# A change to a kernel

A Trainium2 kernel in raw Bass. Each change is traced through the code before it is run; then its result is given, and at the end why.

## The inputs

From the reference program:

~~~python
D_MODEL = 2048
BATCH = 1
SEQ = 256
DEPTH = 1
DEC_BATCH = 1
DEC_SEQ = 64
PAST_LEN = 512
CHUNK = 64
D_MIX = D_MODEL
GM_WIDTH = D_MIX // 2
GM_HEADS = 8
GM_HEAD_DIM = GM_WIDTH // GM_HEADS
GM_CHUNK = 128
M_WIDTH = D_MIX - GM_WIDTH
M_HEAD_DIM = 64
M_HEADS = M_WIDTH // M_HEAD_DIM
M_GROUPS = 4
M_STATE = 128
M_CONV = 4
CONV_DIM = M_WIDTH + 2 * M_GROUPS * M_STATE
SSD_CHUNK = CHUNK
IN_DIM = 2 * GM_WIDTH + M_WIDTH + CONV_DIM + M_HEADS
SPLITS = (GM_WIDTH, 2 * GM_WIDTH, 2 * GM_WIDTH + M_WIDTH, 2 * GM_WIDTH + M_WIDTH + CONV_DIM)
N_EGROUPS = 4
EXPERTS_PER_GROUP = 4
N_EXPERTS = N_EGROUPS * EXPERTS_PER_GROUP
TOP_K_INNER = 2
D_EXPERT = 512
N_MOD = 6
EPS = 1e-6
kernel_name = "hymba_gmlp_ssd_hmoe_stream_step"
~~~

The reference program's inputs, by name, type and shape:

~~~text
x_prompt: float32 [1, 256, 2048]
x_sample: float32 [1, 64, 2048]
state_ssm: float32 [1, 1, 16, 64, 128]
state_conv: float32 [1, 1, 3, 2048]
c_prompt: float32 [1, 2048]
c_sample: float32 [1, 2048]
norm1_g: float32 [1, 2048]
norm2_g: float32 [1, 2048]
w_ada: float32 [1, 2048, 12288]
b_ada: float32 [1, 12288]
w_in: float32 [1, 2048, 5136]
gm_ln_g: float32 [1, 1024]
gm_ln_b: float32 [1, 1024]
gm_w_s: float32 [1, 8, 128, 128]
gm_b_s: float32 [1, 8, 128]
conv_w: float32 [1, 4, 2048]
conv_b: float32 [1, 2048]
dt_bias: float32 [1, 16]
a_log: float32 [1, 16]
d_skip: float32 [1, 16]
mnorm_g: float32 [1, 1024]
w_out: float32 [1, 2048, 2048]
w_router_group: float32 [1, 2048, 4]
b_router_group: float32 [1, 4]
w_router_expert: float32 [1, 2048, 16]
b_router_expert: float32 [1, 16]
w_gate: float32 [1, 16, 2048, 512]
w_up: float32 [1, 16, 2048, 512]
w_down: float32 [1, 16, 512, 2048]
final_norm_g: float32 [2048]
~~~

## The kernel

This version passes the check below. Parts that the changes do not touch are left out, as marked.

~~~python
from contextlib import ExitStack
import concourse.bass as bass
from concourse import mybir
from concourse.alu_op_type import AluOpType as ALU
F32 = mybir.dt.float32
I32 = mybir.dt.int32
U32 = mybir.dt.uint32
ACT = mybir.ActivationFunctionType
AX = mybir.AxisListType
P = 128
D = 2048
KT = D // P
SEQ, DEC = 256, 64
TOK = SEQ + DEC
NT = [128, 128, 64]
OFF = [0, 128, 256]
STREAM = [0, 0, 1]
# ... lines 18 to 25 left out
N = 512
HALF = N // 2
FE = 512
NE = 16
# ... lines 30 to 36 stand in the diff
        self.i = self.per = self.base = None
    def loop(self, i, per):
        self.i, self.per, self.base = i, per, self.n
    def end(self, rounds):
        assert self.n == self.base + self.per, (self.n - self.base)
        self.n = self.base + self.per * rounds
        self.i = None
# ... lines 44 to 47 left out
def trunk(nc, x_prompt, x_sample, state_ssm, state_conv, c_prompt, c_sample, norm1_g, norm2_g, w_ada, b_ada,
# ... lines 49 to 52 left out
    with ctx:
        def sem(name):
            return ctx.enter_context(nc.semaphore(name))
        TOTAL = 53200
        arena = ctx.enter_context(nc.sbuf_tensor("arena", [P, TOTAL], F32))
        ptr = [0]
        def at(off, *dims):
            size = 1
            for d in dims:
                size *= d
            assert off + size <= TOTAL
            v = arena[:, off:off + size]
            if len(dims) == 2:
                v = v.rearrange("p (a b) -> p a b", a=dims[0])
            if len(dims) == 3:
                v = v.rearrange("p (a b c) -> p a b c", a=dims[0], b=dims[1])
            return v
        def take(*dims):
            size = 1
            for d in dims:
                size *= d
            off = ptr[0]
            ptr[0] += size
            return at(off, *dims)
        SLOT = 4096
        W0, W1, A0, A1, E0, E1 = range(6)
        ptr[0] = 4 * SLOT
        ident, upper, after, before, ones, iota = (take(P) for _ in range(6))
        cT = take(KT, 32)
        craw = take(2, KT)
        modrow = take(2, N)
        wdt = take(KT, HEADS)
        wr = take(KT, 20)
# ... lines 86 to 90 left out
        bada = take(6, KT)
        gn = take(2, KT)
        modp = take(2, 2, KT)
        modq = take(4, 2, KT)
# ... lines 95 to 98 left out
        st = take(96)
# ... lines 100 to 105 left out
        SA = R1 + 6144
# ... lines 107 to 111 left out
        MX = SA + 4608
        mixT = at(MX, 16, TOK)
        csto = at(MX, D)
        HT = MX + 5120
        hT = at(HT, KT, TOK)
# ... lines 117 to 127 left out
        WT = at(TE + 4096, 8, P)
        END = TE + 5120
# ... lines 130 to 138 stand in the diff
        slot_off = [0, SLOT, 2 * SLOT, 3 * SLOT, EB, EB + SLOT]
        slots_ada = [at(o, 2, D) for o in slot_off]
        slots_w = [at(o, 8, N) for o in slot_off]
        yrow = at(0, 6, D)
        Xe, XeT, Ye = at(HT, D), at(HT + 2048, KT, P), at(HT + 4096, D)
# ... lines 144 to 147 left out
        top1, top2, mask, gsel, prod = (take(3, NE) for _ in range(5))
        pay = take(3, COLS, 4)
        lg = take(3, 20)
# ... lines 151 to 163 stand in the diff
        slot_in = [sem(f"slot{k}_in") for k in range(6)]
        slot_used = [sem(f"slot{k}_used") for k in range(6)]
        x_in = [sem(f"x{j}_in") for j in range(3)]
        cond_in, rows_in, gmraw_in, straw_in, small_in = map(sem, ("cond_in", "rows_in", "gmraw_in", "straw_in", "small_in"))
        consts, pe_consts, cT_clear, cT_ready = map(sem, ("consts", "pe_consts", "cT_clear", "cT_ready"))
# ... lines 169 to 175 stand in the diff
        sa_x, sa_s, xs_out, scm_out, xdt_ready = map(sem, ("sa_x", "sa_s", "xs_out", "scm_out", "xdt_ready"))
        ta_ready, seg, e_out, m_ready, ydiag, yoff, y_read = map(
            sem, ("ta_ready", "seg", "e_out", "m_ready", "ydiag", "yoff", "y_read"))
# ... lines 179 to 181 left out
        lng_in, v_out, v_cen, v_sq, v_var, v_std, vn_ready, gmv_stored = map(
            sem, ("lng_in", "v_out", "v_cen", "v_sq", "v_var", "v_std", "vn_ready", "gmv_stored"))
# ... lines 184 to 192 stand in the diff
            sem, ("Pm_ready", "info", "idx_ready", "Xe_in", "XTp", "XeT_v", "XeT_s"))
        sil_out, hid_ready, HTp, hidT_ready, Ye_v, Ye_s, iout_ready, scattered, routed = map(
# ... lines 195 to 203 stand in the diff
                 2: ["sa0"], 3: ["sb0"], 4: ["sc0"], 5: ["sd0"], 7: ["se0"], 8: ["sf0", "sa1"],
                 9: ["sb1"], 10: ["sc1"], 11: ["sd1"], 12: ["se1"], 13: ["sf1", "sa2"],
                 14: ["sb2"], 15: ["sc2"], 16: ["sd2"], 17: ["se2"], 18: ["sf2", "mf", "ln"], 19: ["so"],
# ... lines 207 to 212 stand in the diff
        def _(sp):
# ... lines 214 to 216 left out
            def ada(slot, m, k):
                sp.dma_start(slots_ada[slot], w_ada_v[:, 2 * k:2 * k + 2, bass.ds(m * D, D)]).then_inc(slot_in[slot], 16)
# ... lines 219 to 270 left out
            sp.wait_ge(gmv_stored, 16)
            def expert(e, i):
# ... lines 273 to 278 stand in the diff
                    else:
                        w = w_gate if kind == "g" else w_up
                        src = w[0, bass.ds(e, 1)].rearrange("e (p t) n -> p (e t) n", t=KT)[:, 8 * half:8 * half + 8, :]
                        dst = slots_w[s]
# ... lines 283 to 287 left out
            passes = sp.value_load(nit[0:1, 0:1].bitcast(I32), min_val=1, max_val=PASSES)
# ... lines 289 to 293 left out
            ye_rows = ye_d.rearrange("(r h) (k n) -> r h k n", h=2, k=2)
            for j in range(3):
                for c in range(2):
# ... lines 297 to 303 stand in the diff
                sp.wait_ge(out_ready, j + 1)
                sp.dma_start(dst, x1[0:n, j, :]).then_inc(stored, 16)
            sp.wait_ge(stored, 48)
        @block.gpsimd
        def _(pool):
# ... lines 309 to 332 left out
            pool.dma_start(wdt, w_in[0].rearrange("(p t) n -> p t n", t=KT)[:, :, DT0:DT0 + HEADS]).then_inc(small_in, 16)
            pool.dma_start(wrg, w_router_group[0].rearrange("(p t) n -> p t n", t=KT)).then_inc(small_in, 16)
# ... lines 335 to 342 stand in the diff
                    pool.wait_ge(xin_out, 8 * i + (k + 2))
                    pool.tensor_copy(cst[:, bass.ds(c, 1), 0:3], xin[:, bass.ds(c, 1), SEQ:SEQ + 3])
                    pool.tensor_copy(cst[:, bass.ds(c, 1), 3:6], xin[:, bass.ds(c, 1), CW - 3:CW]).then_inc(raw_saved, 1)
# ... lines 346 to 353 stand in the diff
            pool.dma_start(lng[:, 0, :], gm_ln_g[0].partition_broadcast(P)).then_inc(lng_in, 16)
# ... lines 355 to 368 left out
            pool.wait_ge(slot_used[W1], 14)
            pool.wait_ge(gm_ready, 6)
# ... lines 371 to 419 stand in the diff
                act.activation(cT[:, :, b], craw[:, b, :], ACT.Silu).then_inc(cT_ready, 1)
            for j in range(3):
# ... lines 422 to 426 left out
                    act.wait_ge(ssq, j)
# ... lines 428 to 451 stand in the diff
                    if c == 0:
# ... lines 453 to 541 left out
            for n in range(4, 10):
                for quarter in range(4):
                    if quarter == 3:
# ... lines 545 to 565 stand in the diff
                    act.activation(h2T[:, 4 * q:4 * q + 4, OFF[j]:OFF[j] + NT[j]],
                                   PB[k % 4][:, :].rearrange("p (c l) -> p c l", c=4)[:, :, 0:NT[j]], ACT.Copy).then_inc(h2T_s, 1)
            act.wait_ge(gexp_in, 1)
            act.activation(gw, gw, ACT.Exp).then_inc(gexp, 1)
# ... lines 570 to 586 stand in the diff
                    i = NE * p + e
                    act.wait_ge(slot_used[E1], i + 1)
# ... lines 589 to 601 left out
        def _(pe):
            mm, tr = nc.tensor.matmul, nc.tensor.transpose
            def arrived(slot, uses):
                pe.wait_ge(slot_in[slot], 16 * uses)
            def ada(slot, t0):
                for t in (t0, t0 + 1):
                    for j in range(4):
                        last = mm(PB[7][32 * j:32 * j + 32, :], lhsT=cT[:, t, :], rhs=slots_ada[slot][:, t - t0, j * N:j * N + N],
                                  start=(t == 0), stop=(t == KT - 1))
                last.then_inc(slot_used[slot], 1)
            def tiles(banks, xT_, t, w, start, stop):
                for j in range(2):
                    mm(banks[j][:, :], lhsT=xT_[:, t, OFF[j]:OFF[j] + P], rhs=w, start=start, stop=stop)
                for k in range(2):
                    last = mm(banks[2][DEC * k:DEC * k + DEC, 0:HALF], lhsT=xT_[:, t, SEQ:TOK], rhs=w[:, HALF * k:HALF * k + HALF],
# ... lines 617 to 627 stand in the diff
                    if t == 0:
                        pe.wait_ge(xn, j + 1)
                    if t >= 4 and j == 0:
                        pe.wait_ge((hT_v, hT_s)[t % 2], (t - 4) // 2 + 1)
# ... lines 632 to 637 stand in the diff
            tr(PB[0][:, P:P + 16], rows16[0:16, :], ident[0:16, 0:16]).then_inc(rowsT, 1)
# ... lines 639 to 645 left out
            pe.wait_ge(hT_s, 7)
            for c in range(8):
# ... lines 648 to 654 stand in the diff
                for c in range(2):
                    pe.wait_ge(xin_out, 8 * i + (4 * c + 1))
                    if c == 0:
# ... lines 658 to 663 stand in the diff
                                          start=(half == 0 and t == 0), stop=(half == 1 and t == 7))
                        last.then_inc(slot_used[slot], 1)
# ... lines 666 to 817 left out
            with pe.Fori(0, 2) as i:
                for c, (sa, sb, na, nb) in enumerate(((A0, A1, 21, 21), (W0, W1, 15, 15))):
                    pe.wait_ge(outp_read, 6 * i + (3 * c + 1))
                    for half, slot, uses in ((0, sa, na), (1, sb, nb)):
                        arrived(slot, i + uses)
                        if half == 1 or c == 1:
                            pe.wait_ge(gT_out, 6)
# ... lines 825 to 850 stand in the diff
                    mm(PB[6][:, 16 * j:16 * j + 16], lhsT=before if k == j else ones, rhs=mask[:, k, :], start=(k == 0), stop=(k == j))
# ... lines 852 to 859 stand in the diff
                    last = mm(PB[7][:, 0:4], lhsT=Pm[:, j, :], rhs=pay[:, j, bass.ds(e, 1), :] if not isinstance(e, int) else pay[:, j, e, :],
                              start=(j == 0), stop=(j == 2))
                last.then_inc(info, 1)
# ... lines 863 to 869 left out
            def expert(i, few):
# ... lines 871 to 886 left out
# ... lines 887 to 892 stand in the diff
                for slot, t0 in ((W0, 0), (W1, 2)):
                    arrived(slot, i + 17)
                    for t in range(t0, t0 + 2):
                        for c in range(4):
# ... lines 897 to 901 left out
                            else:
                                last = mm(PB[2 + c // 2 + 2 * (c % 2)][:, :], lhsT=hidT[:, P * t:P * t + P], rhs=w,
                                          start=(t == 0), stop=(t == 3))
# ... lines 905 to 914 stand in the diff
# ... lines 915 to 920 left out
        def _(dve):
            V = nc.vector
            step = Steps(dve, dve_step)
            def col(k, n=1, r=P):
                return st[0:r, k:k + n]
# ... lines 926 to 945 left out
            for k in range(2):
                dve.wait_ge(gmT, k + 1)
                V.tensor_tensor(WT[:, 4 * k:4 * k + 4, :], PB[1 + k][:, :].rearrange("p (h t) -> p h t", h=4),
                                upper.unsqueeze(1).to_broadcast([P, 4, P]), ALU.mult).then_inc(gm_out_v, 1)
# ... lines 950 to 967 stand in the diff
                    t = bass.ds(8 * i + k, 1)
# ... lines 969 to 1116 left out
            for n in range(4, 10):
                for quarter in range(4):
# ... lines 1119 to 1131 stand in the diff
                        n = NT[j]
                        cols = bass.ds(1024 * i + N * c, N)
# ... lines 1134 to 1136 left out
                        else:
                            for h in range(2):
                                q = slice(DEC * h, DEC * h + DEC)
                                last = V.tensor_tensor(tmp[0:n, HALF * h:HALF * h + HALF], PB[4 * c + j][q, 0:HALF],
# ... lines 1141 to 1186 stand in the diff
# ... lines 1187 to 1220 left out
            def c16(a):
                return a.to_broadcast([P, 3, NE])
# ... lines 1223 to 1252 stand in the diff
                V.scalar_tensor_tensor(slotno, fold, small[:, one(i)], iota, ALU.mult, ALU.add).then_inc(slotno_ready, 1)
                dve.wait_ge(slotno_ready, i + 1)
                for j in range(3):
                    last = V.tensor_scalar(Pm[:, j, :], slotno, rk[:, j, one(i)], None, ALU.is_equal)
# ... lines 1257 to 1298 stand in the diff
                V.tensor_tensor(x1[0:n, j, :], x1[0:n, j, :], r0, ALU.add).then_inc(xf_ready, 1)
# ... lines 1300 to 1328 left out
~~~

## The check

Each version is built for the chip and then run in the instruction-level simulator with its race detector on. The run must end, and the outputs must be finite and agree with the reference within bounds. A version can fail by a data race, a semaphore race, a deadlock, NaN or inf, wrong values, a read of memory that it has not written, or a refusal by the build. The simulator fills memory that was never written with NaN and refuses most reads of bytes that still belong to an earlier tile.

## Change 1, to the kernel above

~~~diff
--- before.py
+++ after.py
@@ -30,7 +30,7 @@
 EPS = 1e-6
 OOB = 4096
 PASSES = 3
-COLS = PASSES * NE + 2
+COLS = PASSES * NE + 3
 class Steps:
     def __init__(self, eng, sem):
         self.eng, self.sem, self.n = eng, sem, 0
@@ -130,9 +130,10 @@
         stout = at(SA, 16, P)
         x1 = at(R1, 3, D)
         g1b = at(SA, 2, D)
-        h2p = at(SA, 2, D)
+        sq4 = at(SA + 4096, N)
         h2T = mixT
         s2b, a2b = at(HT, 2, D), at(HT + 4096, 2, D)
+        h2p = [at(SA, D), at(SA + 2048, D), at(SLOT, D)]
         tmp = modrow[:, 0, :]
         EB = VB
         assert EB + 2 * SLOT == END
@@ -151,13 +152,13 @@
         gw, goh, eoh1, eoh2, ein, eq, w4 = (take(3, 4) for _ in range(7))
         rt = take(3, 8)
         rk = take(3, COLS)
-        gtab, itab, iin, iout, nit, tokm = take(COLS), take(COLS), take(1), take(2), take(2), take(3)
+        gtab, itab, iin, iout, nit, tokm = take(COLS), take(COLS), take(1), take(1), take(2), take(3)
         small, small_pe = take(COLS), take(COLS)
-        in_add, out_add, half_add = take(COLS), take(COLS), take(COLS)
+        out_mul, out_add = take(COLS), take(COLS)
         hi, fold = take(1), take(P)
         assert ptr[0] <= MX, ptr[0]
         PB = [ctx.enter_context(nc.psum_tensor(f"bank{i}", [P, N], F32)) for i in range(8)]
-        mod_d = nc.dram_tensor("mod_rows", (6, 2, D), F32).ap()
+        mod_d = nc.dram_tensor("mod_rows", (4, 2, D), F32).ap()
         modf_d = nc.dram_tensor("mod_final", (4, 2, D), F32).ap()
         h2_d = nc.dram_tensor("h2_rows", (TOK, D), F32).ap()
         ye_d = nc.dram_tensor("expert_rows", (4 * TOK, D // 2), F32).ap()
@@ -169,7 +170,8 @@
         ssq, var, std, xn = map(sem, ("ssq", "var", "std", "xn"))
         xT, hT_v, hT_s = map(sem, ("xT", "hT_v", "hT_s"))
         rowsT, rows_out, gmT, gm_out_v, stTp, st_out = map(sem, ("rowsT", "rows_out", "gmT", "gm_out_v", "stTp", "st_out"))
-        modrow_out, mod_stored, modp_in, h1_ready = map(sem, ("modrow_out", "mod_stored", "modp_in", "h1_ready"))
+        modrow_out, mod_stored, modT, mod_ready, h1_v, h1_s = map(
+            sem, ("modrow_out", "mod_stored", "modT", "mod_ready", "h1_v", "h1_s"))
         xin_out, raw_saved, conv_acc, conv_silu, pads = map(sem, ("xin_out", "raw_saved", "conv_acc", "conv_silu", "pads"))
         dtp, dt_read, adt_ready, cum, cum_out, spe = map(sem, ("dtp", "dt_read", "adt_ready", "cum", "cum_out", "spe"))
         cs_t, cs_out, cs_stored = map(sem, ("cs_t", "cs_out", "cs_stored"))
@@ -184,9 +186,10 @@
         mixp, mix_read, u_out, gm_ready, gT, gT_out = map(sem, ("mixp", "mix_read", "u_out", "gm_ready", "gT", "gT_out"))
         modq_in, modf_ready, modf_stored, g1_in, s2_in, xr_in = map(
             sem, ("modq_in", "modf_ready", "modf_stored", "g1_in", "s2_in", "xr_in"))
-        outp_read, x1_ready, ssq2, var2, std2, h2_ready, h2_stored = map(
-            sem, ("outp_read", "x1_ready", "ssq2", "var2", "std2", "h2_ready", "h2_stored"))
-        h2Tp, h2T_v, h2T_s, lgp, lg_read = map(sem, ("h2Tp", "h2T_v", "h2T_s", "lgp", "lg_read"))
+        outp_read, x1_ready, ssq2, var2, std2, rstd2, h2_ready, h2_sample, tab_clear = map(
+            sem, ("outp_read", "x1_ready", "ssq2", "var2", "std2", "rstd2", "h2_ready", "h2_sample", "tab_clear"))
+        h2_stored = [sem(f"h2_stored{j}") for j in range(3)]
+        h2Tp, h2T_v, h2T_s, lgp = map(sem, ("h2Tp", "h2T_v", "h2T_s", "lgp"))
         gexp, gexp_in, mask_ready, rankp, tables, xf_ready = map(
             sem, ("gexp", "gexp_in", "mask_ready", "rankp", "tables", "xf_ready"))
         Pm_ready, info, idx_ready, Xe_in, XTp, XeT_v, XeT_s = map(
@@ -195,9 +198,8 @@
             sem, ("sil_out", "hid_ready", "HTp", "hidT_ready", "Ye_v", "Ye_s", "iout_ready", "scattered", "routed"))
         tail_in, fsq, fvar, fstd, out_ready, stored = map(
             sem, ("tail_in", "fsq", "fvar", "fstd", "out_ready", "stored"))
-        yrow_in = [sem(f"yrow{j}_in") for j in range(3)]
-        a_ready, dt_abs, Xe_clear, gather_due, scatter_due, Ye_free = map(
-            sem, ("a_ready", "dt_abs", "Xe_clear", "gather_due", "scatter_due", "Ye_free"))
+        a_ready, dt_abs, Xe_clear, indirect_due, Ye_free = map(
+            sem, ("a_ready", "dt_abs", "Xe_clear", "indirect_due", "Ye_free"))
         dve_step, pool_step, iota_int, slotno_ready = map(sem, ("dve_step", "pool_step", "iota_int", "slotno_ready"))
         block = ctx.enter_context(nc.Block())
         HOOKS = {0: ["cs"], 1: ["cum"],
@@ -207,6 +209,8 @@
                  20: ["gm0"], 21: ["gm1"], 22: ["gm2"], 23: ["gu0"]}
         def pos(c):
             return 4 * (3 - c // 4) + c % 4
+        def by_t(a, out=False):
+            return a.rearrange("q (t p) -> q p t" if out else "q (p t) -> q p t", t=KT)
         def col_of(n):
             return XBC0 + 3 * N - N * n
         @block.sync
@@ -273,6 +277,9 @@
                 for s, kind, half in order:
                     if not isinstance(i, int) or before_moe[s]:
                         sp.wait_ge(slot_used[s], i + before_moe[s])
+                    if isinstance(i, int) and s == W1:
+                        sp.wait_ge(h2_stored[2], 16)
+                        sp.wait_ge(h2Tp, 12)
                     if kind == "d":
                         src = w_down[0, bass.ds(e, 1)].rearrange("e (t p) n -> p (e t) n", p=P)[:, 2 * half:2 * half + 2, :]
                         dst = slots_ada[s]
@@ -297,7 +304,7 @@
                     r = c * TOK + OFF[j]
                     for h in range(2):
                         sp.dma_start(yrow[0:NT[j], 2 * j + c, :].rearrange("q (k h n) -> q h k n", k=2, h=2)[:, h],
-                                     ye_rows[r:r + NT[j], h]).then_inc(yrow_in[j], 16)
+                                     ye_rows[r:r + NT[j], h]).then_inc(x_in[j], 16)
             for j in range(3):
                 n = NT[j]
                 dst = y_prompt[0, OFF[j]:OFF[j] + n, :] if j < 2 else y_sample[0]
@@ -335,8 +342,6 @@
             pool.dma_start(wre, w_router_expert[0].rearrange("(p t) n -> p t n", t=KT)).then_inc(small_in, 16)
             pool.dma_start(br[:, 0:4], b_router_group[0].partition_broadcast(P)).then_inc(small_in, 16)
             pool.dma_start(br[:, 4:20], b_router_expert[0].partition_broadcast(P)).then_inc(small_in, 16)
-            pool.wait_ge(mod_stored, 64)
-            pool.dma_start(modp, mod_d[0:2].rearrange("m b (p t) -> p m b t", t=KT)).then_inc(modp_in, 16)
             with pool.Fori(0, 2) as i:
                 for k in range(8):
                     c = 8 * i + k
@@ -346,8 +351,8 @@
             pool.wait_ge(cs_out, 4)
             pool.dma_start(conv_prompt[0, 0], csto[0:3, :]).then_inc(cs_stored, 16)
             pool.dma_start(conv_sample[0, 0], csto[3:6, :]).then_inc(cs_stored, 16)
-            pool.wait_ge(mod_stored, 192)
-            pool.dma_start(modq, mod_d[2:6].rearrange("m b (p t) -> p m b t", t=KT)).then_inc(modq_in, 16)
+            pool.wait_ge(mod_stored, 128)
+            pool.dma_start(modq, mod_d.rearrange("m b (p t) -> p m b t", t=KT)).then_inc(modq_in, 16)
             pool.wait_ge(modf_ready, 1)
             pool.dma_start(modf_d.rearrange("m b (p t) -> p m b t", t=KT), modq).then_inc(modf_stored, 16)
             pool.wait_ge(ydiag, 12)
@@ -371,49 +376,77 @@
             for b in range(2):
                 pool.dma_start(s2b[:, b, :], modf_d[1, b].partition_broadcast(P)).then_inc(s2_in, 16)
                 pool.dma_start(a2b[:, b, :], modf_d[2, b].partition_broadcast(P)).then_inc(s2_in, 16)
-            for j in range(3):
-                pool.wait_ge(h2_ready, j + 1)
-                pool.dma_start(h2_d[OFF[j]:OFF[j] + NT[j], :], h2p[0:NT[j], j % 2, :]).then_inc(h2_stored, 16)
-            pool.wait_ge(h2_stored, 48)
+            pool.wait_ge(s2_in, 64)
+            pool.wait_ge(h2_sample, 1)
+            o = by_t(h2p[2][0:DEC], out=True)
+            pool.tensor_tensor(o, o, by_t(a2b[0:DEC, 1, :]), ALU.mult).then_inc(h2_sample, 1)
+            pool.wait_ge(h2_sample, 2)
+            pool.tensor_tensor(o, o, by_t(s2b[0:DEC, 1, :]), ALU.add).then_inc(h2_sample, 1)
+            pool.wait_ge(h2_sample, 3)
+            pool.dma_start(h2_d[SEQ:TOK, :], h2p[2][0:DEC]).then_inc(h2_stored[2], 16)
+            pool.wait_ge(h2_stored[1], 16)
+            pool.wait_ge(h2Tp, 8)
+            pool.memset(arena[:, SA + 2048:MX], 0.0).then_inc(tab_clear, 1)
+            pool.wait_ge(h2_ready, 2)
+            pool.memset(Xe, 0.0).then_inc(Xe_clear, 1)
+            last_row, last_result, last_half = pool.to_reg(TOK - 1), pool.to_reg(2 * TOK - 1), pool.to_reg(4 * TOK - 1)
+            def few_of(i):
+                return pool.value_load(small_pe[0:1, slice(i, i + 1) if isinstance(i, int) else bass.ds(i, 1)].bitcast(I32), min_val=0, max_val=1)
+            def gather(i):
+                few = few_of(i)
+                def rows(n):
+                    pool.sem_inc(indirect_due, 1)
+                    pool.indirect_dma_start(out=Xe[0:n], out_offset=None, in_=h2_d,
+                                            in_offset=bass.IndirectOffsetOnAxis(ap=iin[0:n].bitcast(U32), axis=0),
+                                            bounds_check=last_row, oob_is_err=False).then_inc(Xe_in, 16)
+                with pool.If(few > 0):
+                    rows(64)
+                with pool.Else():
+                    rows(P)
+            def scatter(i):
+                few = few_of(i)
+                def rows(dst, src, last):
+                    pool.sem_inc(indirect_due, 1)
+                    pool.indirect_dma_start(out=dst, out_offset=bass.IndirectOffsetOnAxis(ap=iout.bitcast(U32), axis=0),
+                                            in_=src, in_offset=None, bounds_check=last, oob_is_err=False).then_inc(scattered, 16)
+                with pool.If(few > 0):
+                    rows(ye_d, Ye[:, 0:1024], last_half)
+                with pool.Else():
+                    rows(ye_d.rearrange("(r h) n -> r (h n)", h=2), Ye, last_result)
+            pool.wait_ge(Xe_clear, 1)
+            for k in range(3):
+                pool.wait_ge(h2_stored[k], 16)
+            pool.wait_ge(idx_ready, 1)
+            gather(0)
+            pool.sem_inc(Ye_free, 1)
             pool.wait_ge(tables, 1)
             passes = pool.value_load(nit[0:1, 0:1].bitcast(I32), min_val=1, max_val=PASSES)
-            last_row, last_half = pool.to_reg(TOK - 1), pool.to_reg(4 * TOK - 1)
-            def gather():
-                pool.sem_inc(gather_due, 1)
-                pool.indirect_dma_start(out=Xe, out_offset=None, in_=h2_d,
-                                        in_offset=bass.IndirectOffsetOnAxis(ap=iin.bitcast(U32), axis=0),
-                                        bounds_check=last_row, oob_is_err=False).then_inc(Xe_in, 16)
-            pool.wait_ge(Xe_clear, 1)
-            pool.wait_ge(idx_ready, 1)
-            gather()
-            pool.sem_inc(Ye_free, 1)
+            pool.wait_ge(idx_ready, 2)
+            pool.wait_ge(XTp, 4)
+            gather(1)
             with pool.Fori(0, passes) as p:
                 with pool.Fori(0, NE) as e:
                     i = NE * p + e
-                    pool.wait_ge(idx_ready, i + 2)
-                    pool.wait_ge(XTp, 4 * i + 4)
-                    gather()
+                    pool.wait_ge(idx_ready, i + 3)
+                    pool.wait_ge(XTp, 4 * i + 8)
+                    gather(i + 2)
                     pool.wait_ge(iout_ready, i + 1)
                     pool.wait_ge(Ye_v, 2 * i + 3)
                     pool.wait_ge(Ye_s, 2 * i + 3)
-                    pool.sem_inc(scatter_due, 1)
-                    for h in range(2):
-                        pool.indirect_dma_start(out=ye_d, out_offset=bass.IndirectOffsetOnAxis(ap=iout[:, h:h + 1].bitcast(U32), axis=0),
-                                                in_=Ye[:, 1024 * h:1024 * h + 1024], in_offset=None, bounds_check=last_half,
-                                                oob_is_err=False).then_inc(scattered, 16)
-                    pool.wait_ge(scattered, 32 * i + 32)
+                    scatter(i)
+                    pool.wait_ge(scattered, 16 * i + 16)
                     pool.sem_inc(Ye_free, 1)
-            pool.wait_ge(Xe_in, 16 * NE * passes + 16)
+            pool.wait_ge(Xe_in, 16 * NE * passes + 32)
             pool.sem_inc(routed, 1)
             pool.wait_ge(cs_stored, 32)
         @block.scalar
         def _(act):
             act.sem_inc(modrow_out, 1)
             act.sem_inc(xin_out, 1)
+            for b, src in enumerate((c_prompt, c_sample)):
+                act.dma_start(craw[:, b, :], src[0].rearrange("(p t) -> p t", t=KT)).then_inc(cond_in, 16)
             for j, (src, n) in enumerate(((x_prompt[0, 0:P, :], P), (x_prompt[0, P:SEQ, :], P), (x_sample[0], DEC))):
                 act.dma_start(x[0:n, j, :], src).then_inc(x_in[j], 16)
-            for b, src in enumerate((c_prompt, c_sample)):
-                act.dma_start(craw[:, b, :], src[0].rearrange("(p t) -> p t", t=KT)).then_inc(cond_in, 16)
             act.wait_ge(cond_in, 32)
             act.wait_ge(cT_clear, 1)
             for b in range(2):
@@ -428,24 +461,33 @@
                 act.activation(sq[0:n, :], x[0:n, j, :], ACT.Square, accum_out=st[0:n, j:j + 1]).then_inc(ssq, 1)
             act.wait_ge(var, 1)
             act.activation(st[:, 6:9], st[:, 3:6], ACT.Sqrt).then_inc(std, 1)
-            def modrow_move(m, buf, used):
+            def modrow_out_of_bank(buf, used):
                 act.wait_ge(slot_used[A1], used)
                 act.activation(modrow[:, buf, :], PB[7][:, :], ACT.Copy).then_inc(modrow_out, 1)
+            def modrow_move(m, buf, used):
+                modrow_out_of_bank(buf, used)
                 act.wait_ge(modrow_out, m + 2)
                 for b in range(2):
-                    act.dma_start(mod_d[bass.ds(m, 1), b].rearrange("m (j n) -> (m j) n", j=4),
+                    act.dma_start(mod_d[bass.ds(m - 2, 1), b].rearrange("m (j n) -> (m j) n", j=4),
                                   modrow[b:b + 97:32, buf, :]).then_inc(mod_stored, 16)
-            modrow_move(0, 0, 2)
-            modrow_move(1, 1, 4)
+            modrow_out_of_bank(0, 2)
             for t in range(1, KT, 2):
                 act.wait_ge(xT, t + 1)
                 act.activation(hT[:, t, :], PB[3 + t % 4][:, 0:TOK], ACT.Copy).then_inc(hT_s, 1)
             act.wait_ge(stTp, 2)
             for k in range(2):
                 act.activation(stT[:, 1, k * N:k * N + N], PB[3 + k][:, :], ACT.Copy).then_inc(st_out, 1)
+            modrow_out_of_bank(1, 4)
+            act.wait_ge(mod_ready, 2)
+            act.wait_ge(hT_v, 8)
+            for t in range(2, KT, 3):
+                for b, (o, n) in enumerate(((0, SEQ), (SEQ, DEC))):
+                    last = act.activation(hT[:, t, o:o + n], hT[:, t, o:o + n], ACT.Identity,
+                                          scale=modp[:, 1, b, t:t + 1], bias=modp[:, 0, b, t:t + 1])
+                last.then_inc(h1_s, 1)
             act.wait_ge(small_in, 176)
             act.activation(hb[:, 1, :], hb[:, 1, :], ACT.Exp).then_inc(a_ready, 1)
-            act.wait_ge(mod_stored, 64)
+            act.wait_ge(mod_ready, 1)
             with act.Fori(0, 2) as i:
                 for c in range(2):
                     act.wait_ge(slot_used[W1], 2 * i + (5 + c))
@@ -545,21 +587,29 @@
                         evac(n)
                         if n in (5, 7):
                             if n == 5:
-                                act.wait_ge(mod_stored, 128)
+                                act.wait_ge(mod_stored, 64)
                             modrow_move((n + 3) // 2, (n - 5) // 2, 4 + 2 * (n + 1))
                     for name in HOOKS.get(4 * (n - 4) + quarter, []):
                         hook(name)
             hook("gu1")
-            for j in range(3):
-                n = NT[j]
-                act.wait_ge(x1_ready, 1)
-                if j:
-                    act.wait_ge(ssq2, j)
-                act.activation(h2p[0:n, 1, :], x1[0:n, j, :], ACT.Square,
-                               accum_out=st[0:n, j:j + 1]).then_inc(ssq2, 1)
+            act.sem_inc(ssq2, 1)
+            with act.Fori(0, 2) as i:
+                for c in range(2):
+                    for j in range(3):
+                        n = NT[j]
+                        act.wait_ge(x1_ready, 6 * i + (3 * c + j + 1))
+                        act.wait_ge(ssq2, 6 * i + (3 * c + j + 1))
+                        act.activation(sq4[0:n], x1[0:n, j, bass.ds(1024 * i + N * c, N)], ACT.Square,
+                                       accum_out=st[0:n, bass.ds(6 * i + (3 * c + j), 1)]).then_inc(ssq2, 1)
             act.wait_ge(var2, 1)
             act.activation(st[:, 6:9], st[:, 3:6], ACT.Sqrt).then_inc(std2, 1)
+            act.wait_ge(slot_used[W1], 16)
+            act.wait_ge(rstd2, 1)
+            act.activation(by_t(h2p[2][0:DEC], out=True), by_t(x1[0:DEC, 2, :]), ACT.Copy, scale=st[0:DEC, 11:12]).then_inc(h2_sample, 1)
             for k in range(3 * 4):
+                if k in (0, 4):
+                    act.wait_ge(h2_ready, k // 4 + 1)
+                    act.dma_start(h2_d[OFF[k // 4]:OFF[k // 4] + P, :], h2p[k // 4]).then_inc(h2_stored[k // 4], 16)
                 if k % 2:
                     j, q = k // 4, k % 4
                     act.wait_ge(h2Tp, k + 1)
@@ -570,17 +620,17 @@
             act.wait_ge(gexp_in, 2)
             act.activation(rt[:, :, 2:3], rt[:, :, 1:2], ACT.Exp).then_inc(gexp, 1)
             act.wait_ge(gexp_in, 2)
-            act.wait_ge(h2_stored, 48)
+            act.wait_ge(h2_stored[0], 16)
             for b in range(2):
                 act.dma_start(g2b[:, b, :], modf_d[3, b].partition_broadcast(P)).then_inc(tail_in, 16)
             act.dma_start(gfin, final_norm_g.partition_broadcast(P)).then_inc(tail_in, 16)
-            act.wait_ge(tables, 1)
-            passes = act.value_load(nit[0:1, 0:1].bitcast(I32), min_val=1, max_val=PASSES)
             def xt_out(i):
                 for k in (1, 3):
                     act.wait_ge(XTp, 4 * i + (k + 1))
                     act.activation(XeT[:, 4 * k:4 * k + 4, :], PB[2 + k][:, :].rearrange("p (c l) -> p c l", c=4), ACT.Copy).then_inc(XeT_s, 1)
             xt_out(0)
+            act.wait_ge(tables, 1)
+            passes = act.value_load(nit[0:1, 0:1].bitcast(I32), min_val=1, max_val=PASSES)
             act.sem_inc(Ye_s, 1)
             with act.Fori(0, passes) as p:
                 with act.Fori(0, NE) as e:
@@ -617,11 +667,9 @@
                               start=start, stop=stop)
                 return last
             pe.wait_ge(cT_ready, 2)
-            with pe.Fori(0, 2) as m:
-                pe.wait_ge(modrow_out, m + 1)
-                for k in range(8):
-                    arrived(k % 4, 2 * m + (k // 4 + 1))
-                    ada(k % 4, 2 * k)
+            for k in range(8):
+                arrived(k % 4, k // 4 + 1)
+                ada(k % 4, 2 * k)
             pe.wait_ge(pe_consts, 1)
             for t in range(KT):
                 for j in range(3):
@@ -632,6 +680,10 @@
                     n = NT[j]
                     last = tr(PB[3 + t % 4][:, OFF[j]:OFF[j] + n], x[0:n, j, :].rearrange("q (p t) -> q t p", t=KT)[:, t, :], ident[0:n, 0:n])
                 last.then_inc(xT, 1)
+            pe.wait_ge(modrow_out, 2)
+            for k in range(4):
+                arrived(k, 3)
+                ada(k, 2 * k)
             pe.wait_ge(rows_in, 80)
             for c in range(16):
                 tr(PB[0][:, 8 * pos(c):8 * pos(c) + 8], rows8[0:8, c * P:c * P + P], ident[0:8, 0:8])
@@ -648,7 +700,19 @@
                 last = tr(PB[3 + c // 4][:, P * (c % 4):P * (c % 4) + P], straw[:, c, :], ident)
                 if c % 4 == 3:
                     last.then_inc(stTp, 1)
-            pe.wait_ge(h1_ready, 1)
+            for k in range(4, 8):
+                arrived(k % 4, 4)
+                ada(k % 4, 2 * k)
+            pe.wait_ge(modrow_out, 3)
+            pe.wait_ge(hT_v, 8)
+            pe.wait_ge(hT_s, 8)
+            for m in range(2):
+                for t in range(KT):
+                    for j in range(4):
+                        q = slice(32 * j, 32 * j + 32)
+                        last = mm(PB[6][q, 384 + 32 * m + 2 * t:386 + 32 * m + 2 * t], lhsT=modrow[q, m, t::KT], rhs=ident[q, 32 * j:32 * j + 2],
+                                  start=True, stop=True)
+            last.then_inc(modT, 1)
             pe.wait_ge(rows_out, 1)
             pe.wait_ge(gm_out_v, 2)
             with pe.Fori(0, 2) as i:
@@ -658,6 +722,9 @@
                         pe.wait_ge(st_out, 2)
                     for half, slot in ((0, W0), (1, W1)):
                         arrived(slot, 2 * i + (5 + c))
+                        if c == 0:
+                            pe.wait_ge(h1_v, (6, 11)[half])
+                            pe.wait_ge(h1_s, (2, 5)[half])
                         for ch in range(4):
                             for t in range(8):
                                 last = mm(PB[ch][:, 0:TOK], lhsT=slots_w[slot][:, t, ch * P:ch * P + P], rhs=hT[:, 8 * half + t, :],
@@ -825,26 +892,33 @@
                         for k, t in enumerate(range(8, 16) if half == 0 else (4, 5, 6, 7, 0, 1, 2, 3)):
                             last = tiles(PB[4 * c:4 * c + 3], mixT, t, slots_w[slot][:, t % 8, :], half == 0 and k == 0, half == 1 and k == 7)
                         last.then_inc(slot_used[slot], 1)
+            def logits(j):
+                pe.wait_ge(h2T_v, 2 * j + 2)
+                pe.wait_ge(h2T_s, 2 * j + 2)
+                for t in range(KT):
+                    last = mm(PB[7][0:NT[j], 32 * j:32 * j + 20], lhsT=h2T[:, t, OFF[j]:OFF[j] + NT[j]], rhs=wr[:, t, :],
+                              start=(t == 0), stop=(t == KT - 1))
+                last.then_inc(lgp, 1)
             for k in range(12):
                 j, q = k // 4, k % 4
                 n = NT[j]
                 if q == 0:
-                    pe.wait_ge(h2_ready, j + 1)
+                    if j < 2:
+                        pe.wait_ge(h2_ready, j + 1)
+                    else:
+                        pe.wait_ge(h2_sample, 3)
                 if k == 0:
                     pe.wait_ge(outp_read, 16)
                 if k >= 4:
                     pe.wait_ge((h2T_v, h2T_s)[k % 2], (k - 4) // 2 + 1)
                 for c in range(4):
                     t = 4 * q + c
-                    last = tr(PB[k % 4][:, P * c:P * c + n], h2p[0:n, j % 2, P * t:P * t + P], ident[0:n, 0:n])
+                    last = tr(PB[k % 4][:, P * c:P * c + n], h2p[j][0:n, P * t:P * t + P], ident[0:n, 0:n])
                 last.then_inc(h2Tp, 1)
-            for j in range(3):
-                pe.wait_ge(h2T_v, 2 * j + 2)
-                pe.wait_ge(h2T_s, 2 * j + 2)
-                for t in range(KT):
-                    last = mm(PB[7][0:NT[j], 32 * j:32 * j + 20], lhsT=h2T[:, t, OFF[j]:OFF[j] + NT[j]], rhs=wr[:, t, :],
-                              start=(t == 0), stop=(t == KT - 1))
-            last.then_inc(lgp, 1)
+                if k == 7:
+                    logits(0)
+            logits(1)
+            logits(2)
             pe.wait_ge(mask_ready, 1)
             for j in range(3):
                 for k in range(j + 1):
@@ -852,8 +926,6 @@
             for k in range(3):
                 last = mm(PB[6][:, 48:64], lhsT=ones, rhs=mask[:, k, :], start=(k == 0), stop=(k == 2))
             last.then_inc(rankp, 1)
-            pe.wait_ge(tables, 1)
-            passes = pe.value_load(nit[0:1, 0:1].bitcast(I32), min_val=1, max_val=PASSES)
             def slot_info(i, e):
                 pe.wait_ge(Pm_ready, i + 1)
                 for j in range(3):
@@ -887,6 +959,7 @@
                 for t in range(2 if few else 4):
                     last = tr(PB[6][:, P * t:P * t + P], hid[:, P * t:P * t + P], ident)
                 last.then_inc(HTp, 1)
+                slot_info(i + 2, i + 2)
                 pe.wait_ge(hidT_ready, i + 1)
                 pe.wait_ge(XeT_v, 2 * i + 4)
                 pe.wait_ge(XeT_s, 2 * i + 4)
@@ -905,10 +978,12 @@
                     last.then_inc(slot_used[slot], 1)
             slot_info(0, 0)
             transpose_rows(0)
+            slot_info(1, 1)
+            pe.wait_ge(tables, 1)
+            passes = pe.value_load(nit[0:1, 0:1].bitcast(I32), min_val=1, max_val=PASSES)
             with pe.Fori(0, passes) as p:
                 with pe.Fori(0, NE) as e:
                     i = NE * p + e
-                    slot_info(i + 1, i + 1)
                     few = pe.value_load(small_pe[0:1, bass.ds(i, 1)].bitcast(I32), min_val=0, max_val=1)
                     pe.wait_ge(XeT_v, 2 * i + 2)
                     pe.wait_ge(XeT_s, 2 * i + 2)
@@ -950,18 +1025,21 @@
             dve.wait_ge(xT, 16)
             step(V.memset(xin[:, :, 0:3], 0.0))
             V.tensor_copy(xin[:, :, 3 + SEQ:6 + SEQ], cwT[:, :, 5:8]).then_inc(pads, 1)
-            dve.wait_ge(small_in, 176)
-            dve.wait_ge(modp_in, 16)
-            for k in range(2):
-                step(V.tensor_tensor(modp[:, k], modp[:, k], bada[:, k:k + 1, :].to_broadcast([P, 2, KT]), ALU.add))
-            step(V.scalar_tensor_tensor(modp[:, 1], modp[:, 1], 1.0, gn[:, 0:1, :].to_broadcast([P, 2, KT]), ALU.add, ALU.mult))
             V.tensor_copy(wr[:, :, 0:4], wrg)
             V.tensor_copy(wr[:, :, 4:20], wre)
+            dve.wait_ge(modT, 1)
+            for k in range(2):
+                step(V.tensor_tensor(modp[:, k], PB[6][:, 384 + 32 * k:416 + 32 * k].rearrange("p (t b) -> p b t", b=2),
+                                     bada[:, k:k + 1, :].to_broadcast([P, 2, KT]), ALU.add))
+            V.scalar_tensor_tensor(modp[:, 1], modp[:, 1], 1.0, gn[:, 0:1, :].to_broadcast([P, 2, KT]), ALU.add, ALU.mult).then_inc(mod_ready, 2)
+            dve.wait_ge(mod_ready, 2)
             dve.wait_ge(hT_s, 8)
             for t in range(KT):
+                if t % 3 == 2:
+                    continue
                 for b, (o, n) in enumerate(((0, SEQ), (SEQ, DEC))):
                     last = V.tensor_scalar(hT[:, t, o:o + n], hT[:, t, o:o + n], modp[:, 1, b, t:t + 1], modp[:, 0, b, t:t + 1], ALU.mult, ALU.add)
-            last.then_inc(h1_ready, 1)
+                last.then_inc(h1_v, 1)
             with dve.Fori(0, 2) as i:
                 step.loop(i, 8 * 3)
                 for k in range(8):
@@ -1119,13 +1197,12 @@
                     for name in HOOKS.get(4 * (n - 4) + quarter, []):
                         hook(name)
             hook("gu1")
-            dve.wait_ge(mod_stored, 192)
+            dve.wait_ge(mod_stored, 128)
             V.memset(tmp, 0.0).then_inc(outp_read, 4)
             dve.wait_ge(outp_read, 4)
             dve.wait_ge(g1_in, 32)
             dve.wait_ge(xr_in, 48)
             with dve.Fori(0, 2) as i:
-                step.loop(i, 6)
                 for c, slot in enumerate((A1, W1)):
                     dve.wait_ge(slot_used[slot], i + (21, 15)[c])
                     for j in range(3):
@@ -1141,46 +1218,39 @@
                                                        g1b[q, 1, bass.ds(1024 * i + (N * c + HALF * h), HALF)], ALU.mult)
                         last.then_inc(outp_read, 1)
                         dve.wait_ge(outp_read, k)
-                        step(V.tensor_tensor(x1[0:n, j, cols], x1[0:n, j, cols], tmp[0:n], ALU.add))
-                step.end(2)
-            V.memset(col(0, 3), 1.0).then_inc(x1_ready, 1)
-            dve.wait_ge(ssq2, 3)
+                        V.tensor_tensor(x1[0:n, j, cols], x1[0:n, j, cols], tmp[0:n], ALU.add).then_inc(x1_ready, 1)
+                        dve.wait_ge(x1_ready, 6 * i + (3 * c + j + 1))
+            dve.wait_ge(ssq2, 13)
+            V.tensor_tensor(col(0, 3), col(0, 3), col(3, 3), ALU.add)
+            step(V.tensor_tensor(col(6, 3), col(6, 3), col(9, 3), ALU.add))
+            step(V.tensor_tensor(col(0, 3), col(0, 3), col(6, 3), ALU.add))
             V.tensor_scalar(col(3, 3), col(0, 3), 1.0 / D, EPS, ALU.mult, ALU.add).then_inc(var2, 1)
             dve.wait_ge(std2, 1)
-            step(V.reciprocal(col(9, 3), col(6, 3)))
+            V.reciprocal(col(9, 3), col(6, 3)).then_inc(rstd2, 1)
+            dve.wait_ge(rstd2, 1)
             dve.wait_ge(s2_in, 64)
-            def by_t(a):
-                return a.rearrange("q (p t) -> q p t", t=KT)
             def h2_out(k):
                 j, q = k // 4, k % 4
                 dve.wait_ge(h2Tp, k + 1)
                 V.tensor_copy(h2T[:, 4 * q:4 * q + 4, OFF[j]:OFF[j] + NT[j]],
                               PB[k % 4][:, :].rearrange("p (c l) -> p c l", c=4)[:, :, 0:NT[j]]).then_inc(h2T_v, 1)
-            for j in range(3):
-                n = NT[j]
-                if j == 2:
-                    dve.wait_ge(h2_stored, 32)
-                    dve.wait_ge(h2Tp, 4)
-                o = h2p[0:n, j % 2, :].rearrange("q (t p) -> q p t", t=KT)
-                b = STREAM[j]
-                step(V.scalar_tensor_tensor(o, by_t(x1[0:n, j, :]), col(9 + j, 1, n), by_t(a2b[0:n, b, :]), ALU.mult, ALU.mult))
-                V.tensor_tensor(o, o, by_t(s2b[0:n, b, :]), ALU.add).then_inc(h2_ready, 1)
+            for j in range(2):
+                o = by_t(h2p[j], out=True)
+                step(V.scalar_tensor_tensor(o, by_t(x1[:, j, :]), col(9 + j), by_t(a2b[:, 0, :]), ALU.mult, ALU.mult))
+                V.tensor_tensor(o, o, by_t(s2b[:, 0, :]), ALU.add).then_inc(h2_ready, 1)
                 if j:
-                    h2_out(4 * j - 4)
-                    h2_out(4 * j - 2)
-            h2_out(8)
-            h2_out(10)
-            dve.wait_ge(h2_ready, 3)
-            dve.wait_ge(h2_stored, 48)
-            step(V.memset(arena[:, SA + 2048:MX], 0.0))
-            V.memset(Xe, 0.0).then_inc(Xe_clear, 1)
+                    h2_out(0)
+                    h2_out(2)
+            for k in (4, 6, 8, 10):
+                h2_out(k)
+            dve.wait_ge(tab_clear, 1)
             V.tensor_scalar(tokm, tok, 1.0, -float(OOB), ALU.mult, ALU.add)
             V.tensor_scalar(hi, tok[:, 0:1], 63.5, None, ALU.is_gt)
             V.tensor_scalar(fold, iota, 63.5, -64.0, ALU.is_gt, ALU.mult)
             step(V.memset(rk, -1.0))
             for k in range(3):
                 V.tensor_scalar(w4[:, k, :], iota[:, 0:4], -1.0, 4.0, ALU.mult, ALU.add)
-            dve.wait_ge(lgp, 1)
+            dve.wait_ge(lgp, 3)
             for j in range(3):
                 last = V.tensor_tensor(lg[0:NT[j], j, :], PB[7][0:NT[j], 32 * j:32 * j + 20], br[0:NT[j], :], ALU.add)
             step(last)
@@ -1223,30 +1293,22 @@
             step(V.tensor_tensor(gsel, top1, c16(rt[:, :, 6:7]), ALU.mult))
             step(V.tensor_tensor(prod, top2, c16(rt[:, :, 7:8]), ALU.mult))
             step(V.tensor_tensor(gsel, gsel, prod, ALU.add))
-            for p in range(PASSES):
+            def payload(p):
                 c = slice(NE * p, NE * p + NE)
                 step(V.tensor_copy(pay[:, :, c, 0], c16(tokm.unsqueeze(2))))
                 step(V.scalar_tensor_tensor(pay[:, :, c, 1], top2, float(TOK), c16(tokm.unsqueeze(2)), ALU.mult, ALU.add))
-                step(V.tensor_scalar(pay[:, :, c, 1], pay[:, :, c, 1], 2.0, None, ALU.mult))
                 step(V.tensor_copy(pay[:, :, c, 2], gsel))
-            dve.wait_ge(rankp, 1)
             ranks = PB[6][:, 0:48].rearrange("p (j e) -> p j e", j=3)
-            for p in range(PASSES):
+            def rank(p):
+                c = slice(NE * p, NE * p + NE)
                 step(V.scalar_tensor_tensor(prod, ranks, 1.0 - P * p, mask, ALU.add, ALU.mult))
-                step(V.tensor_scalar(rk[:, :, NE * p:NE * p + NE], prod, -1.0, None, ALU.add))
-            for p in range(PASSES):
-                step(V.tensor_scalar(small[:, NE * p:NE * p + NE], PB[6][:, 48:64], P * p + 64.5, None, ALU.is_lt))
-            V.tensor_copy(small_pe.bitcast(I32), small)
-            V.tensor_scalar(half_add, small, float(OOB), 1.0, ALU.mult, ALU.add)
-            step(V.tensor_scalar(out_add, small, hi, None, ALU.mult))
-            V.tensor_scalar(in_add, out_add, float(OOB), float(OOB), ALU.mult, ALU.add)
-            step(V.tensor_scalar(out_add, out_add, float(2 * OOB), None, ALU.add))
-            step(V.tensor_reduce(rt[:, 0, 0:1], PB[6][:, 48:64], AX.X, ALU.max))
-            step(V.tensor_scalar(rt[:, 0, 1:2], rt[:, 0, 0:1], float(2 * P), 1.0, ALU.is_gt, ALU.add))
-            step(V.tensor_scalar(rt[:, 0, 0:1], rt[:, 0, 0:1], float(P), None, ALU.is_gt))
-            V.tensor_tensor(nit[:, 0:1].bitcast(I32), rt[:, 0, 0:1], rt[:, 0, 1:2], ALU.add).then_inc(tables, 1)
-            dve.wait_ge(tables, 1)
-            passes = dve.value_load(nit[0:1, 0:1].bitcast(I32), min_val=1, max_val=PASSES)
+                step(V.tensor_scalar(rk[:, :, c], prod, -1.0, None, ALU.add))
+                step(V.tensor_scalar(small[:, c], PB[6][:, 48:64], P * p + 64.5, None, ALU.is_lt))
+            def slot_tables(c):
+                V.tensor_copy(small_pe[:, c].bitcast(I32), small[:, c])
+                step(V.tensor_scalar(out_mul[:, c], small[:, c], 1.0, None, ALU.add))
+                step(V.tensor_scalar(out_add[:, c], small[:, c], hi, None, ALU.mult))
+                step(V.scalar_tensor_tensor(out_add[:, c], out_mul[:, c], float(OOB), out_add[:, c], ALU.mult, ALU.add))
             def one(i):
                 return slice(i, i + 1) if isinstance(i, int) else bass.ds(i, 1)
             def pick(i):
@@ -1257,42 +1319,55 @@
                 last.then_inc(Pm_ready, 1)
             def indices(i):
                 dve.wait_ge(info, i + 1)
-                V.tensor_tensor(itab[:, one(i)], PB[7][:, 1:2], out_add[:, one(i)], ALU.add)
+                V.scalar_tensor_tensor(itab[:, one(i)], PB[7][:, 1:2], out_mul[:, one(i)], out_add[:, one(i)], ALU.mult, ALU.add)
                 V.tensor_copy(gtab[:, one(i)], PB[7][:, 2:3])
-                V.tensor_tensor(iin.bitcast(U32), PB[7][:, 0:1], in_add[:, one(i)], ALU.add).then_inc(idx_ready, 1)
+                V.tensor_scalar(iin.bitcast(U32), PB[7][:, 0:1], float(OOB), None, ALU.add).then_inc(idx_ready, 1)
+            payload(0)
+            dve.wait_ge(rankp, 1)
+            rank(0)
+            slot_tables(slice(0, NE))
+            pick(0)
+            indices(0)
+            for p in range(1, PASSES):
+                payload(p)
+                rank(p)
+            slot_tables(slice(NE, COLS))
+            step(V.tensor_reduce(rt[:, 0, 0:1], PB[6][:, 48:64], AX.X, ALU.max))
+            step(V.tensor_scalar(rt[:, 0, 1:2], rt[:, 0, 0:1], float(2 * P), 1.0, ALU.is_gt, ALU.add))
+            step(V.tensor_scalar(rt[:, 0, 0:1], rt[:, 0, 0:1], float(P), None, ALU.is_gt))
+            V.tensor_tensor(nit[:, 0:1].bitcast(I32), rt[:, 0, 0:1], rt[:, 0, 1:2], ALU.add).then_inc(tables, 1)
+            dve.wait_ge(tables, 1)
+            passes = dve.value_load(nit[0:1, 0:1].bitcast(I32), min_val=1, max_val=PASSES)
             def xt_out(i):
                 for k in (0, 2):
                     dve.wait_ge(XTp, 4 * i + (k + 1))
                     V.tensor_copy(XeT[:, 4 * k:4 * k + 4, :], PB[2 + k][:, :].rearrange("p (c l) -> p c l", c=4)).then_inc(XeT_v, 1)
-            pick(0)
-            indices(0)
             pick(1)
             xt_out(0)
+            indices(1)
+            pick(2)
             dve.sem_inc(Ye_v, 1)
             dve.sem_inc(hid_ready, 1)
             with dve.Fori(0, passes) as p:
                 with dve.Fori(0, NE) as e:
                     i = NE * p + e
-                    dve.wait_ge(Xe_in, 16 * i + 16)
-                    indices(i + 1)
-                    pick(i + 2)
-                    dve.wait_ge(idx_ready, i + 1)
-                    dve.wait_ge(Ye_free, i + 1)
-                    V.tensor_copy(iout[:, 0:1].bitcast(U32), itab[:, one(i)])
-                    V.tensor_tensor(iout[:, 1:2].bitcast(U32), itab[:, one(i)], half_add[:, one(i)], ALU.add).then_inc(iout_ready, 1)
                     dve.wait_ge(slot_used[A1], i + 23)
                     dve.wait_ge(sil_out, i + 1)
                     V.scalar_tensor_tensor(hid, PB[1][:, :], gtab[:, one(i)], sil, ALU.mult, ALU.mult).then_inc(hid_ready, 1)
                     xt_out(i + 1)
                     dve.wait_ge(HTp, i + 1)
                     V.tensor_copy(hidT, PB[6][:, :]).then_inc(hidT_ready, 1)
+                    indices(i + 2)
+                    pick(i + 3)
+                    dve.wait_ge(Ye_free, i + 1)
+                    V.tensor_copy(iout.bitcast(U32), itab[:, one(i)]).then_inc(iout_ready, 1)
                     dve.wait_ge(slot_used[W1], i + 17)
                     for k in (0, 2):
                         V.tensor_copy(Ye[:, k * N:k * N + N], PB[2 + k][:, :]).then_inc(Ye_v, 1)
             dve.wait_ge(tail_in, 48)
             for j in range(3):
                 n, b = NT[j], STREAM[j]
-                dve.wait_ge(yrow_in[j], 64)
+                dve.wait_ge(x_in[j], 80)
                 r0, r1 = yrow[0:n, 2 * j, :], yrow[0:n, 2 * j + 1, :]
                 step(V.tensor_tensor(r0, r0, r1, ALU.add))
                 step(V.tensor_tensor(r0, r0, g2b[0:n, b, :], ALU.mult))
~~~

### Trace

1. Hunks in order.
   - COLS goes 50→51. h2p becomes three tiles, the third at SLOT; sq4 is new. iout shrinks to one column, out_mul replaces two tables, and mod_d has 4 rows.
   - Semaphores: modT, mod_ready, h1_v, h1_s, rstd2, h2_sample, tab_clear and h2_stored[3] are new. x_in takes over yrow_in.
   - SP gates W1. Pool loses the modp load and gains the sample row, memsets and If-selected gathers and scatters.
   - ACT copies modrow, scales part of hT, squares in quarters and stores h2. PE splits the ada rounds, transposes modrow into PB[6], and moves logits and slot_info.
   - DVE builds modp from PSUM, loses two waits and a block of memsets, and reorders tables, indices and picks.

2. Space. Before: pay 600, rk 150, seven tables 350, iout 2. After: 612, 153, six tables 306, iout 1. The total shrinks, so `assert ptr[0] <= MX` still holds.

3. Does the PE transposition place the rows correctly? `lhsT=modrow[q, m, t::KT]` is 32x32 and `ident[q, 32*j:32*j+2]` picks rows 0 and 1 of quadrant j. Output partition 32j+p' gets element 512j+16p'+t, which is index (p t) with p=32j+p'. Columns run 384+32m+2t+b; DVE reads them as `p (t b) -> p b t`. For m=0,t=0: 384–385; m=1,t=15: 446–447, inside the bank. Each row tile writes its own quadrant; the Trainium skill (PSUM page) measures the collision between row tiles in one bank × quadrant. No partial sums are kept, so `start=True` loses nothing. The earlier readers of PB[6] are closed by `hT_s, 8`.

4. Ada counts. A1 is slot 3, so slot_used[A1] reads 1, 2 after round 0 and 3, 4 after round 1. ACT copies at 2 and 4. modrow_out goes 1→2→3, matching PE's waits 2 and 3. Later moves wait m+2, that is 4 for m=2. Rows m-2 run 0..3. mod_stored reaches 64 after m=2,3 and 128 after m=5. modrow is free for reuse once `mod_ready` shows that PE read it.

5. hT scaling. DVE skips t=2,5,8,11,14, leaving 6 below t=8 and 11 in all; ACT has 2 and 5. PE waits (6,11) and (2,5). Agreement.

6. What went with the removed DVE block? The deleted lines are `dve.wait_ge(small_in, 176)` and `dve.wait_ge(modp_in, 16)`. The second guarded a DMA that is gone. The first guarded DMAs that remain: `pool.dma_start(wrg, ...).then_inc(small_in, 16)` and the like for wre. DVE now runs `dve.wait_ge(xT, 16)`, the pad writes, then `V.tensor_copy(wr[:, :, 0:4], wrg)` and `V.tensor_copy(wr[:, :, 4:20], wre)`.

7. Does another edge order these reads? xT=16 comes from PE transposes, whose printed waits are cT_ready, slot_in, pe_consts, xn, hT_v and hT_s. gmT comes from PE. None follows small_in. ACT's `act.wait_ge(small_in, 176)` stands after its wait for mod_ready 2, which DVE raises after these copies, so it cannot order them. The Trainium skill (DMA page) states that only the full completion count shows that data landed. In the printed lines nothing orders the wrg and wre loads before the copies. DVE lines 926–945 are left out; a wait there would make the deleted one redundant.

8. Residual norm. ssq2 starts at 1; twelve squares wait 1..12 and end at 13, which DVE awaits. Columns 0..11 fold in three adds, with a step before each dependent one. x1_ready runs 1..12. outp_read ends at 4+12=16.

9. Sample row at SLOT. ACT writes after `slot_used[W1], 16`, Pool raises h2_sample to 2 then 3, waiting on its own increment between the two operations. PE reads at 3. SP refills W1 only after h2_stored[2]=16 and h2Tp=12. Those do not depend on the MoE loads, so no cycle follows.

10. Pool memsets. The SA+2048 clear waits h2_stored[1] and h2Tp 8, covering h2p[1]; sq4 was last used before var2. The Xe clear waits h2_ready 2, after DVE's last read of s2b[:,0]. DVE table writes wait tab_clear. PE needs h2T_v 3 at k=8, raised by h2_out(4), which precedes that wait. logits(0..2) raise lgp to 3.

11. Expert indices. With few=1, out_mul=2 and out_add=8192+hi: row 2r+hi. With few=0: r over 640 rows. Empty slots give 8192 or 4096, out of bounds in both. gather(i+2) waits XTp 4i+8, after rows of i+1 were transposed. At i=0, 8; at i=47, 196. The last gather is 49 and pick goes to 50, inside 51 columns cleared earlier. Xe_in total is 16·NE·passes+32, matching two prologue gathers.

12. Does iin change under a running gather? indices(i+2) waits info i+3. PE raises it after HTp, and DVE's xt_out(i+1) before HTp shows transposed rows of gather i+1. Closed. Ye_free i+1 guards iout. x_in[j] reaches 16+64=80.

13. Weighing: counts, addresses and the routing pipeline hold. The deleted small_in wait leaves wrg and wre reads beside Pool's DMA writes with no printed ordering, on every schedule for a race detector. Values could well be right by timing, so the forecast is a data race, with the unprinted DVE prologue as the remaining doubt.

Verdict before the run: it fails with a data race (chance of passing: 42 in 100).

### Result

The version failed with a data race.

~~~text
RaceCondition: Single-core race (core 0)
READ(arena) without proper synchronization with prior op WRITE(arena) that updates small_in to 128, but this READ only waited on small_in >= 0. The prior op is SDMA packets on SWDGE queue 0 (qPoolDynamic) engines 0,1,2,3,4,5,6,7,8,9,10,11,12,13,14,15 (#14 on engine 0).
Prior Instruction I-400 :  PL DMACopy out=[dt.float32@arena_set+19299:[[53200, 128], [1, 64]]] in=[dt.float32@in_w_router_group_dram_set:[[64, 128], [1, 64]]] queue=qPoolDynamic mode=Copy oob_is_err=True cce_op=AluOpType.bypass single_packet=False ant_dge_precooked=False  update:S[small_in]+=16
Current Instruction I-3881 : DVE TensorCopy out=[dt.float32@arena_set+18976:[[53200, 128], [20, 16], [1, 4]]] in=[dt.float32@arena_set+19299:[[53200, 128], [1, 64]]] 
~~~

## Trying a fix

Steps 6 and 7 found it. The write that brings `small_in` to 128 is Pool's `wrg` load (I-400, arena 19299); the read at `small_in >= 0` is DVE's I-3881, `V.tensor_copy(wr[:, :, 0:4], wrg)`. A wait for the full 176 before it covers `wre` and later `bada` reads too.

~~~diff
--- before.py
+++ after.py
@@ -1026,4 +1026,5 @@
             step(V.memset(xin[:, :, 0:3], 0.0))
             V.tensor_copy(xin[:, :, 3 + SEQ:6 + SEQ], cwT[:, :, 5:8]).then_inc(pads, 1)
+            dve.wait_ge(small_in, 176)
             V.tensor_copy(wr[:, :, 0:4], wrg)
             V.tensor_copy(wr[:, :, 4:20], wre)
~~~

The wait needs all eleven increments of 16, so both router loads have landed before the copies. Pool issues the printed ones before its first loop, and DVE held the same wait before the change, so a cycle is unlikely. PE's reads of `wdt` are then also ordered through `h1_v`. No count or space total moves. The remaining risk is a second fault in the reordered routing or the reused tiles, partly behind left-out lines. Chance of passing: 83 in 100.

The patched version passed the check.

The patched version passed, so in the simulator the restored wait ends the race and no second fault shows; it was not run on a chip. The patch cures the fault: both copies follow the landed loads. It gives up the part of the change that freed the copies from `small_in`. That the wait covers `bada` too is a guess: its load is left out. No other printed place needs mending.

## Why change 1 failed

Rule, from the DMA page of the Trainium skill: only a DMA's full completion count shows that its data has landed, so in this kernel a reader such as the router copies needs a wait that covers it, its own or one that is ordered before the read. Before the change DVE's own wait for the full count stood ahead of both router copies. A chip is exposed as well: with a late load the copies would put into `wr` whatever bytes `wrg` or `wre` held before. How often the early DMAs would lose that race is not run.

The trace in hindsight. The forecast was right. Steps 6 and 7 decided it. The message closes their doubt about DVE's left-out lines: no wait on `small_in` stood there.

Step 1 is false: DVE "loses two waits". The diff removes at least eight: small_in, modp_in, h2_stored at 32 and 48, h2Tp at 4, h2_ready at 3, and the loop's Xe_in and idx_ready.

Step 11 is false: "Empty slots give 8192 or 4096". With few=1 the sum is 8192+hi, so 8193 where hi is 1; still out of bounds.

Step 11's "cleared earlier" rests on left-out offsets for pay and small, whose columns 48 to 50 no printed line writes by name; rk is set in print. The patched version's pass supports the remaining closures in the simulator.

To carry over. When a wait for a DMA is deleted, as here beside the wait of a load that was replaced, list the remaining reads below it, such as the wrg and wre copies. Find for each what else covers its DMA, such as another wait for the full count of that DMA, either on the reading engine or on another engine whose later signal the reader waits for.
